# A change to a kernel

A Trainium2 kernel in Tile. Each change is traced through the code before it is run; then its result is given, and at the end why.

## The inputs

From the reference program:

~~~python
D_MODEL = 2048
BATCH = 1
SEQ = 256
DEPTH = 1
HEAD_DIM = 128
N_FOX = 6
N_SB = 6
N_MEM = 4
N_MEM_TOK = 256
D_FF = 5632
CONV_W = 3
BLOCK_Q = 128
N_BRANCH = 3
EPS = 1e-6
FOX_W = N_FOX * HEAD_DIM
SB_W = N_SB * HEAD_DIM
MEM_W = N_MEM * HEAD_DIM
IN_COLS = 3 * FOX_W + N_FOX + 3 * SB_W + MEM_W + N_BRANCH * D_MODEL
kernel_name = 'fox_stickbreak_memory_gated_hybrid'
_drawn_inputs = setup_inputs
def setup_inputs(seed: int = 0) -> dict:
    key = jax.random.key(seed)
    ks = jax.random.split(key, 24)
    f32 = jnp.float32
    nrm = lambda k, shape, fan_in: jax.random.normal(k, shape, f32) * (fan_in ** -0.5)
    gain = lambda k, shape: 1.0 + 0.05 * jax.random.normal(k, shape, f32)
    x = jax.random.normal(ks[0], (BATCH, SEQ, D_MODEL), f32)
    mem = jax.random.normal(ks[1], (BATCH, N_MEM_TOK, D_MODEL), f32)
    b_forget = (jnp.linspace(1.0, 6.0, N_FOX, dtype=f32)[None, :]
                + 0.1 * jax.random.normal(ks[4], (DEPTH, N_FOX), f32))
    return {
        'x': x,
        'mem': mem,
        'g_mix': gain(ks[2], (DEPTH, D_MODEL)),
        'w_in': nrm(ks[3], (DEPTH, D_MODEL, IN_COLS), D_MODEL),
        'b_forget': b_forget,
        'g_q_fox': gain(ks[5], (DEPTH, HEAD_DIM)),
        'g_k_fox': gain(ks[6], (DEPTH, HEAD_DIM)),
        'g_mem': gain(ks[7], (DEPTH, D_MODEL)),
        'w_mem_kv': nrm(ks[8], (DEPTH, D_MODEL, 2 * MEM_W), D_MODEL),
        'g_q_mem': gain(ks[9], (DEPTH, HEAD_DIM)),
        'g_k_mem': gain(ks[10], (DEPTH, HEAD_DIM)),
        'w_br_fox': nrm(ks[11], (DEPTH, FOX_W, D_MODEL), FOX_W),
        'w_br_sb': nrm(ks[12], (DEPTH, SB_W, D_MODEL), SB_W),
        'w_br_mem': nrm(ks[13], (DEPTH, MEM_W, D_MODEL), MEM_W),
        'b_gate': 0.01 * jax.random.normal(ks[14], (DEPTH, N_BRANCH, D_MODEL), f32),
        'w_out': nrm(ks[15], (DEPTH, D_MODEL, D_MODEL), D_MODEL),
        'g_ffn': gain(ks[16], (DEPTH, D_MODEL)),
        'w_up': nrm(ks[17], (DEPTH, D_MODEL, 2 * D_FF), D_MODEL),
        'conv_w': nrm(ks[18], (DEPTH, CONV_W, 2 * D_FF), CONV_W),
        'conv_b': 0.01 * jax.random.normal(ks[19], (DEPTH, 2 * D_FF), f32),
        'w_down': nrm(ks[20], (DEPTH, D_FF, D_MODEL), D_FF),
    }
def setup_inputs(seed=0):
    import zlib
    import numpy as np
    out = dict(_drawn_inputs(seed))
    spreads = {}
    factors = {'g_q_fox': 6.513,
     'g_k_fox': 7.273,
     'g_mem': 8.0,
     'g_q_mem': 8.0,
     'g_k_mem': 8.0,
     'b_gate': 8.0,
     'conv_b': 29.339,
     'g_ffn': 5.923}
    for name, (base, spread) in spreads.items():
        noise = np.random.default_rng([zlib.crc32(name.encode()), seed]).standard_normal(out[name].shape)
        drawn = base * np.exp(spread * noise) if base else spread * noise
        out[name] = __import__('jax').numpy.asarray(drawn.astype(out[name].dtype))
    for name, factor in factors.items():
        out[name] = (out[name] * factor).astype(out[name].dtype)
    return out
~~~

## The kernel

This version passes the check below.

~~~python
from collections import deque
from contextlib import ExitStack
import concourse.bass as bass
import concourse.tile as tile
from concourse import mybir
from concourse.masks import make_identity
from concourse._compat import with_exitstack
F32 = mybir.dt.float32
F32R = mybir.dt.float32r
AF = mybir.ActivationFunctionType
ALU = mybir.AluOpType
AX = mybir.AxisListType
P = 128
S = 256
NT = S // P
D = 2048
KT = D // P
HD = 128
N_FOX, N_SB, N_MEM = 6, 6, 4
FOX_W, SB_W, MEM_W = N_FOX * HD, N_SB * HD, N_MEM * HD
D_FF = 5632
FT = D_FF // P
EPS = 1e-6
SCALE = HD ** -0.5
NEG = -3.0e38
C_LOGIT = 3 * FOX_W
C_SB = C_LOGIT + N_FOX
C_MQ = C_SB + 3 * SB_W
C_GATE = C_MQ + MEM_W
PIECE = 1024
WBUFS = 4
SBUFS = 3
BLOCKS = 15
WINDOW = 2
@with_exitstack
def hybrid_block(
    ctx: ExitStack,
    tc: tile.TileContext,
    x: bass.AP,
    mem: bass.AP,
    g_mix: bass.AP,
    w_in: bass.AP,
    b_forget: bass.AP,
    g_q_fox: bass.AP,
    g_k_fox: bass.AP,
    g_mem: bass.AP,
    w_mem_kv: bass.AP,
    g_q_mem: bass.AP,
    g_k_mem: bass.AP,
    w_br_fox: bass.AP,
    w_br_sb: bass.AP,
    w_br_mem: bass.AP,
    b_gate: bass.AP,
    w_out: bass.AP,
    g_ffn: bass.AP,
    w_up: bass.AP,
    conv_w: bass.AP,
    conv_b: bass.AP,
    w_down: bass.AP,
    out: bass.AP,
):
    nc = tc.nc
    nc.scalar.preload_act_table_set("natural_log_exp_and_others")
    cst = ctx.enter_context(tc.tile_pool(name="cst", bufs=1))
    wp = ctx.enter_context(tc.tile_pool(name="wp", bufs=WBUFS))
    xt_pool = ctx.enter_context(tc.tile_pool(name="xt_pool", bufs=1))
    sm = ctx.enter_context(tc.tile_pool(name="sm", bufs=4))
    pp = ctx.enter_context(tc.tile_pool(name="pp", bufs=8, space=bass.MemoryType.PSUM))
    def bank(name):
        return pp.tile([P, 512], F32, tag="bank", name=name)
    waiting, active = deque(), []
    def later(gen):
        waiting.append(gen)
    def tick():
        while waiting and len(active) < WINDOW:
            active.append([waiting.popleft(), 0])
        for a in list(active):
            if a[1] > 0:
                a[1] -= 1
                continue
            try:
                a[1] = next(a[0]) or 0
            except StopIteration:
                active.remove(a)
    issued = set()
    def until(*names):
        while not issued.issuperset(names):
            yield
    def finish():
        while waiting or active:
            tick()
    def piece(src, a, n, name):
        raw = wp.tile([P, PIECE], F32, tag="raw", name=f"raw_{name}")
        hi = wp.tile([P, PIECE], F32R, tag="hi", bufs=SBUFS, name=f"hi_{name}")
        lo = wp.tile([P, PIECE], F32R, tag="lo", bufs=SBUFS, name=f"lo_{name}")
        m = a * n
        nc.sync.dma_start(raw[:, :m].rearrange("p (a n) -> p a n", a=a), src)
        nc.scalar.copy(hi[:, :m], raw[:, :m])
        nc.vector.tensor_tensor(lo[:, :m], raw[:, :m], hi[:, :m].bitcast(F32), ALU.subtract)
        return (
            hi[:, :m].rearrange("p (a n) -> p a n", a=a),
            lo[:, :m].rearrange("p (a n) -> p a n", a=a),
        )
    def product(x_of, w, nk, n0, n, name, before=None, first_step=2):
        ps = [bank(f"{name}_{t}") for t in range(NT)]
        wv = w.rearrange("(k p) n -> p k n", p=P)
        k = 0
        while k < nk:
            a = min(first_step if k < 2 else 2, nk - k)
            wh, wl = piece(wv[:, k : k + a, n0 : n0 + n], a, n, f"{name}_{k}")
            if before is not None:
                before(k)
            for j in range(a):
                first, last = k + j == 0, k + j == nk - 1
                xk = x_of(k + j)
                for t in range(NT):
                    xh = xk[:, t * P : (t + 1) * P]
                    xl = xk[:, S + t * P : S + (t + 1) * P]
                    o = ps[t][:, :n]
                    nc.tensor.matmul(o, lhsT=xh, rhs=wh[:, j, :], start=first, stop=False)
                    nc.tensor.matmul(o, lhsT=xl, rhs=wh[:, j, :], start=False, stop=False)
                    nc.tensor.matmul(o, lhsT=xh, rhs=wl[:, j, :], start=False, stop=last)
            tick()
            k += a
        return ps
    def split_to(dst, src, g=None):
        if g is None:
            nc.scalar.copy(dst[:, :S], src)
            nc.vector.tensor_tensor(dst[:, S:], src, dst[:, :S].bitcast(F32), ALU.subtract)
        else:
            nc.scalar.activation(dst[:, :S], src, AF.Copy, scale=g)
            nc.vector.scalar_tensor_tensor(
                dst[:, S:], src, g, dst[:, :S].bitcast(F32), ALU.mult, ALU.subtract
            )
    def transposed(dst, src, g, k, name):
        ps = bank(f"{name}_{k}")
        for j in range(2):
            for t in range(NT):
                nc.tensor.transpose(
                    ps[:, j * S + t * P : j * S + (t + 1) * P], src[:, t, (k + j) * P : (k + j + 1) * P], ident
                )
        for j in range(2):
            split_to(dst[:, k + j, :], ps[:, j * S : (j + 1) * S], g(k + j))
    ident = cst.tile([P, P], F32, name="ident")
    make_identity(nc, ident)
    xres = cst.tile([P, NT, D], F32, name="xres")
    xv = x[0].rearrange("(t p) d -> p t d", p=P)
    mv = mem[0].rearrange("(t p) d -> p t d", p=P)
    memres = xt_pool.tile([P, NT, D], F32, tag="xt", name="memres")
    def load_rows(q, srcs, name):
        n = sum(r for _, r in srcs)
        rows = cst.tile([n, P], F32, name=f"rows_{name}")
        at_row = 0
        for src, r in srcs:
            q.dma_start(rows[at_row : at_row + r, :], src)
            at_row += r
        return rows
    def to_columns(rows, dst, name):
        n = rows.shape[0]
        ps = bank(f"cols_{name}")
        nc.tensor.transpose(ps[:, :n], rows, ident[:n, :n])
        nc.vector.tensor_copy(dst, ps[:, :n])
    tiles_of = lambda g: g.rearrange("(k p) -> k p", p=P)
    def mem_piece(k):
        nc.sync.dma_start(memres[:, :, k * P : (k + 2) * P], mv[:, :, k * P : (k + 2) * P])
    rows_mem = load_rows(nc.scalar, [(tiles_of(g_mem[0]), KT)], "mem")
    mem_piece(0)
    rows_mix = load_rows(
        nc.scalar,
        [(tiles_of(g_mix[0]), KT), (tiles_of(g_ffn[0]), KT)] + [(g, 1) for g in (g_q_fox, g_k_fox, g_q_mem, g_k_mem)],
        "mix",
    )
    bfor = cst.tile([P, N_FOX], F32, name="bfor")
    nc.scalar.dma_start(bfor, b_forget[0].partition_broadcast(P))
    taps_rows = [load_rows(nc.scalar, [(tiles_of(r), 2 * FT)], f"taps{j}")
                 for j, r in enumerate((conv_w[0, 0], conv_w[0, 1], conv_w[0, 2], conv_b[0]))]
    ones = cst.tile([P, P], F32, name="ones")
    nc.gpsimd.memset(ones, 1.0)
    upto = cst.tile([P, P], F32, name="upto")
    nc.gpsimd.affine_select(
        upto, ones, pattern=[[1, P]], compare_op=ALU.is_ge, fill=0.0, base=0, channel_multiplier=-1
    )
    after = cst.tile([P, P], F32, name="after")
    nc.gpsimd.affine_select(
        after, ones, pattern=[[-1, P]], compare_op=ALU.is_gt, fill=0.0, base=0, channel_multiplier=1
    )
    qscale = cst.tile([P, 1], F32, name="qscale")
    nc.vector.memset(qscale, SCALE)
    gmem_c = cst.tile([P, KT], F32, name="gmem_c")
    to_columns(rows_mem, gmem_c, "mem")
    gmix_c = cst.tile([P, 2 * KT + 4], F32, name="gmix_c")
    gmem = lambda k: gmem_c[:, k : k + 1]
    gmix = lambda k: gmix_c[:, k : k + 1]
    gffn = lambda k: gmix_c[:, KT + k : KT + k + 1]
    gh = cst.tile([P, 4], F32, name="gh")
    taps = cst.tile([P, 4, 2 * FT], F32, name="taps")
    def constants():
        to_columns(rows_mix, gmix_c, "mix")
        for c, s in enumerate((SCALE, 1.0, SCALE, 1.0)):
            nc.vector.tensor_scalar_mul(gh[:, c : c + 1], gmix_c[:, 2 * KT + c : 2 * KT + c + 1], s)
        yield
        for j in range(4):
            to_columns(taps_rows[j], taps[:, j], f"taps{j}")
            yield
    def rsqrt_mean(dst, ss, n, count, name):
        a = sm.tile([P, 16], F32, tag="nwa", name=f"nwa_{name}")
        t = sm.tile([P, 16], F32, tag="nwt", name=f"nwt_{name}")
        y = sm.tile([P, 16], F32, tag="nwy", name=f"nwy_{name}")
        a, t, y = a[:, :n], t[:, :n], y[:, :n]
        nc.vector.tensor_scalar(a, ss, 1.0 / count, EPS, ALU.mult, ALU.add)
        nc.scalar.activation(t, a, AF.Ln)
        nc.scalar.activation(y, t, AF.Exp, scale=-0.5)
        nc.vector.tensor_tensor(t, y, y, ALU.mult)
        nc.vector.scalar_tensor_tensor(t, t, -0.5, a, ALU.mult, ALU.mult)
        nc.vector.scalar_tensor_tensor(dst, t, 1.5, y, ALU.add, ALU.mult)
    def square_part(ss, src, n, name):
        for t in range(NT):
            junk = sm.tile([P, 512], F32, tag="junk", bufs=2, name=f"junk_{name}_{t}_{n}")
            nc.scalar.activation(
                junk, src[:, t, n * 512 : (n + 1) * 512], AF.Square, accum_out=ss[:, t, n : n + 1]
            )
    def row_rstd(dst, ss, name):
        tot = sm.tile([P, NT], F32, tag="tot", name=f"tot_{name}")
        nc.vector.tensor_reduce(tot, ss, AX.X, ALU.add)
        rsqrt_mean(dst, tot, NT, D, name)
    rstd = cst.tile([P, NT], F32, name="rstd")
    rstd_m = cst.tile([P, NT], F32, name="rstd_m")
    rstd_f = cst.tile([P, NT], F32, name="rstd_f")
    ssm = cst.tile([P, NT, 4], F32, name="ssm")
    ssx = cst.tile([P, NT, 4], F32, name="ssx")
    ssf = cst.tile([P, NT, 4], F32, name="ssf")
    mix = ctx.enter_context(ExitStack())
    op = mix.enter_context(tc.tile_pool(name="op", bufs=1))
    bp = mix.enter_context(tc.tile_pool(name="bp", bufs=BLOCKS))
    gp = mix.enter_context(tc.tile_pool(name="gp", bufs=3))
    def block(name, dt=F32):
        return bp.tile([P, 1024], dt, tag="blk", name=name)
    def heads_of(b):
        return b.rearrange("p (h s) -> p h s", h=4)
    def rows_of(b):
        return b.rearrange("p (t n) -> p t n", t=NT)
    def plain_heads(ps, rs, name):
        y = rows_of(block(f"y_{name}"))
        for t in range(NT):
            nc.scalar.activation(y[:, t], ps[t], AF.Copy, scale=rs[:, t : t + 1])
        return y
    def norm_heads(ps, rs, name):
        y = plain_heads(ps, rs, name)
        ss = sm.tile([P, NT * 4], F32, tag="hss", name=f"hss_{name}")
        for t in range(NT):
            sq = sm.tile([P, 512], F32, tag="junk", bufs=2, name=f"sq_{name}_{t}")
            nc.scalar.activation(sq, y[:, t], AF.Square)
            nc.vector.tensor_reduce(
                ss[:, t * 4 : (t + 1) * 4], sq.rearrange("p (h d) -> p h d", h=4), AX.X, ALU.add
            )
        r = sm.tile([P, NT * 4], F32, tag="hr", name=f"hr_{name}")
        rsqrt_mean(r, ss, NT * 4, HD, name)
        for t in range(NT):
            yt = y[:, t].rearrange("p (h d) -> p h d", h=4)
            nc.vector.tensor_tensor(
                yt, yt, r[:, t * 4 : (t + 1) * 4].unsqueeze(2).to_broadcast([P, 4, HD]), ALU.mult
            )
        return y
    def heads_T(y, dst, gs, delay, name):
        yield delay
        for pr in range(2):
            ps = bank(f"hT_{name}_{pr}")
            for j in range(2):
                for t in range(NT):
                    h = 2 * pr + j
                    nc.tensor.transpose(
                        ps[:, j * S + t * P : j * S + (t + 1) * P], y[:, t, h * HD : (h + 1) * HD], ident
                    )
            out_v = dst[:, 2 * pr : 2 * pr + 2].rearrange("p h s -> p (h s)")
            if gs[pr] is None:
                nc.vector.tensor_copy(out_v, ps)
            else:
                nc.vector.tensor_scalar(out_v, ps, gs[pr], None, ALU.mult)
            if pr == 0:
                yield
        issued.add(name)
    memT = op.tile([P, KT, 2 * S], F32R, tag="ot", name="memT")
    transposed(memT, memres, gmem, 0, "mT")
    def next_mem(k):
        if k == 0:
            for kk in range(2, KT, 2):
                mem_piece(kk)
        if k % 2 == 0 and k + 2 < KT:
            transposed(memT, memres, gmem, k + 2, "mT")
    def mem_squares():
        for j in range(4):
            yield 1
            square_part(ssm, memres, j, "m")
        row_rstd(rstd_m, ssm, "m")
    later(mem_squares())
    ps = product(lambda k: memT[:, k], w_mem_kv[0], KT, 0, MEM_W, "mk", before=next_mem, first_step=1)
    for j in range(4):
        c = slice(j * 512, (j + 1) * 512)
        nc.sync.dma_start(xres[:, :, c], xv[:, :, c])
    finish()
    kmT = heads_of(block("kmT"))
    y = norm_heads(ps, rstd_m, "mk")
    xT = xt_pool.tile([P, KT, 2 * S], F32R, tag="xt", name="xT")
    def x_parts():
        for k in range(0, KT, 2):
            transposed(xT, xres, gmix, k, "xT")
            yield
        for j in range(4):
            square_part(ssx, xres, j, "x")
            yield
        row_rstd(rstd, ssx, "x")
    later(constants())
    later(heads_T(y, kmT, (gh[:, 3:4], gh[:, 3:4]), 2, "mk"))
    tick()
    later(x_parts())
    ps = product(lambda k: memT[:, k], w_mem_kv[0], KT, MEM_W, MEM_W, "mv")
    vm = rows_of(block("vm"))
    for t in range(NT):
        nc.scalar.activation(vm[:, t], ps[t], AF.Copy, scale=rstd_m[:, t : t + 1])
    proj = lambda n0, n, name: product(lambda k: xT[:, k], w_in[0], KT, n0, n, name)
    oT = op.tile([P, N_FOX + N_SB + N_MEM, 2 * S], F32R, tag="ot", name="oT")
    def softmax_rows(dst, src, name):
        nm = sm.tile([P, 1], F32, tag="nm", name=f"nm_{name}")
        nc.vector.tensor_reduce(nm, src, AX.X, ALU.max, negate=True)
        rs = sm.tile([P, 1], F32, tag="rs", name=f"rs_{name}")
        nc.scalar.activation(dst, src, AF.Exp, bias=nm, accum_out=rs)
        nc.vector.reciprocal(rs, rs)
        nc.vector.tensor_scalar(dst, dst, rs, None, ALU.mult)
    def weighted(pT, v, h, oh, o):
        c = slice((h % 4) * HD, (h % 4 + 1) * HD)
        vh = v[h // 4]
        nc.tensor.matmul(o[:, :S], lhsT=vh[:, 0, c], rhs=pT[:, :S], start=True, stop=False)
        nc.tensor.matmul(o[:, P:S], lhsT=vh[:, 1, c], rhs=pT[:, S : S + P], start=False, stop=True)
        split_to(oT[:, oh, :], o[:, :S])
    ps = proj(C_MQ, MEM_W, "mq")
    finish()
    qm = heads_of(block("qm"))
    y = norm_heads(ps, rstd, "mq")
    later(heads_T(y, qm, (gh[:, 2:3], gh[:, 2:3]), 2, "mq"))
    def mem_head(h):
        yield from until("mk", "mq")
        b = block(f"sm_{h}")
        s = b[:, : NT * S].rearrange("p (i s) -> p i s", i=NT)
        pT = b[:, NT * S :].rearrange("p (j s) -> p j s", j=NT)
        sp = bank(f"spm_{h}")
        for i in range(NT):
            nc.tensor.matmul(
                sp[:, i * S : (i + 1) * S], lhsT=qm[:, h, i * P : (i + 1) * P], rhs=kmT[:, h], start=True, stop=True
            )
        for i in range(NT):
            softmax_rows(s[:, i], sp[:, i * S : (i + 1) * S], f"m{h}_{i}")
        yield 2
        tp = bank(f"tpm_{h}")
        for i in range(NT):
            for j in range(NT):
                nc.tensor.transpose(tp[:, j * S + i * P : j * S + (i + 1) * P], s[:, i, j * P : (j + 1) * P], ident)
        nc.vector.tensor_copy(b[:, NT * S :], tp)
        yield
        for j in range(NT):
            nc.tensor.matmul(
                sp[:, :S], lhsT=vm[:, j, h * HD : (h + 1) * HD], rhs=pT[:, j], start=j == 0, stop=j == NT - 1
            )
        split_to(oT[:, N_FOX + N_SB + h, :], sp[:, :S])
    qk = [None] * 3
    vf = [None] * 2
    for c in range(3):
        ps = proj(c * 512, 512, f"f{c}")
        qk[c] = heads_of(block(f"qk_fox{c}"))
        y = norm_heads(ps, rstd, f"f{c}")
        gs = [gh[:, 0:1] if 4 * c + 2 * pr < N_FOX else gh[:, 1:2] for pr in range(2)]
        if c == 0:
            for h in range(N_MEM):
                later(mem_head(h))
        later(heads_T(y, qk[c], gs, 2, f"f{c}"))
    ps = proj(1536, 512, "f3")
    vf[0] = rows_of(block("vf0"))
    for t in range(NT):
        nc.scalar.activation(vf[0][:, t], ps[t], AF.Copy, scale=rstd[:, t : t + 1])
    ps = proj(2048, 262, "f4")
    vf[1] = rows_of(block("vf1"))
    fl = cst.tile([P, NT, N_FOX], F32, name="fl")
    for t in range(NT):
        nc.scalar.activation(vf[1][:, t, :256], ps[t][:, :256], AF.Copy, scale=rstd[:, t : t + 1])
        nc.vector.scalar_tensor_tensor(
            fl[:, t], ps[t][:, 256:262], rstd[:, t : t + 1], bfor, ALU.mult, ALU.add
        )
    lf = cst.tile([P, NT, N_FOX], F32, name="lf")
    ab = cst.tile([P, NT, N_FOX], F32, name="ab")
    cq = cst.tile([P, NT, N_FOX], F32, name="cq")
    nc.scalar.activation(ab, fl, AF.Abs)
    nc.scalar.activation(ab, ab, AF.Exp, scale=-1.0)
    nc.scalar.activation(ab, ab, AF.Ln, bias=1.0)
    nc.vector.scalar_tensor_tensor(lf, fl, 0.0, ab, ALU.min, ALU.subtract)
    def running_sums():
        yield 1
        cps = bank("cps")
        nc.tensor.matmul(cps[:, :N_FOX], lhsT=upto, rhs=lf[:, 0], start=True, stop=True)
        nc.tensor.matmul(cps[:, 8 : 8 + N_FOX], lhsT=ones, rhs=lf[:, 0], start=True, stop=False)
        nc.tensor.matmul(cps[:, 8 : 8 + N_FOX], lhsT=upto, rhs=lf[:, 1], start=False, stop=True)
        nc.vector.tensor_copy(cq[:, 0], cps[:, :N_FOX])
        nc.vector.tensor_copy(cq[:, 1], cps[:, 8 : 8 + N_FOX])
        issued.add("sums")
    def fox_head(h):
        yield from until("sums", "f0", "f1", "f2")
        q, k = qk[h // 4][:, h % 4], qk[(N_FOX + h) // 4][:, (N_FOX + h) % 4]
        b = block(f"fx_{h}")
        cb = b[:, :S].rearrange("p (j s) -> p j s", j=NT)
        ck = b[:, S : 2 * S]
        s = (b[:, 2 * S : 2 * S + P], b[:, 2 * S + P : 3 * S + P])
        pT = b[:, : 3 * P]
        nc.vector.tensor_copy(cb, cq[:, :, h : h + 1].to_broadcast([P, NT, P]))
        yield
        A = bank(f"fa_{h}")
        B = bank(f"fb_{h}")
        for j in range(NT):
            nc.tensor.matmul(A[:, j * P : (j + 1) * P], lhsT=cb[:, j], rhs=ident, start=True, stop=True)
        nc.tensor.matmul(B[:, :P], lhsT=q[:, :P], rhs=k[:, :P], start=True, stop=True)
        nc.tensor.matmul(A[:, S:], lhsT=q[:, P:], rhs=k, start=True, stop=True)
        nc.scalar.copy(ck, A[:, :S])
        for i, sp in enumerate((B[:, :P], A[:, S:])):
            nk = (i + 1) * P
            nc.vector.scalar_tensor_tensor(s[i], sp, cq[:, i, h : h + 1], ck[:, :nk], ALU.add, ALU.subtract)
            nc.gpsimd.affine_select(
                s[i][:, nk - P :], s[i][:, nk - P :], pattern=[[-1, P]], compare_op=ALU.is_ge,
                fill=NEG, base=0, channel_multiplier=1,
            )
            softmax_rows(s[i], s[i], f"f{h}_{i}")
        yield 2
        tp = B[:, P:]
        nc.tensor.transpose(tp[:, :P], s[0], ident)
        nc.tensor.transpose(tp[:, P : 2 * P], s[1][:, :P], ident)
        nc.tensor.transpose(tp[:, 2 * P :], s[1][:, P:], ident)
        nc.vector.tensor_copy(pT, tp)
        yield
        weighted(pT, vf, h, h, A)
    later(running_sums())
    for h in range(N_FOX):
        later(fox_head(h))
    qs = [None] * 3
    vs = [None] * 2
    for c in range(3):
        ps = proj(C_SB + c * 512, 512, f"s{c}")
        qs[c] = heads_of(block(f"qk_sb{c}"))
        y = plain_heads(ps, rstd, f"s{c}")
        gs = [qscale if 4 * c + 2 * pr < N_SB else None for pr in range(2)]
        later(heads_T(y, qs[c], gs, 0, f"s{c}"))
    ps = proj(C_SB + 1536, 512, "s3")
    vs[0] = rows_of(block("vs0"))
    for t in range(NT):
        nc.scalar.activation(vs[0][:, t], ps[t], AF.Copy, scale=rstd[:, t : t + 1])
    ps = proj(C_SB + 2048, 256, "s4")
    vs[1] = rows_of(block("vs1"))
    for t in range(NT):
        nc.scalar.activation(vs[1][:, t, :256], ps[t][:, :256], AF.Copy, scale=rstd[:, t : t + 1])
    W3 = 3 * P
    def diagonal(a):
        for c in (0, S):
            nc.gpsimd.affine_select(
                a[:, c : c + P], a[:, c : c + P], pattern=[[1, P]], compare_op=ALU.is_gt,
                fill=0.0, base=0, channel_multiplier=-1,
            )
    def sb_head(h):
        yield from until("s0", "s1", "s2")
        q, k = qs[h // 4][:, h % 4], qs[(N_SB + h) // 4][:, (N_SB + h) % 4]
        b = block(f"sb_{h}")
        lb, l1 = b[:, :W3], b[:, W3 : 2 * W3]
        Z = bank(f"z_{h}")
        z = Z[:, :W3]
        nc.tensor.matmul(z[:, :S], lhsT=k[:, :P], rhs=q, start=True, stop=True)
        nc.tensor.matmul(z[:, S:], lhsT=k[:, P:], rhs=q[:, P:], start=True, stop=True)
        nc.scalar.activation(lb, z, AF.Abs)
        nc.scalar.activation(lb, lb, AF.Exp, scale=-1.0)
        nc.scalar.activation(lb, lb, AF.Ln, bias=1.0)
        nc.vector.scalar_tensor_tensor(lb, z, 0.0, lb, ALU.min, ALU.subtract)
        nc.vector.tensor_tensor(l1, lb, z, ALU.subtract)
        diagonal(l1)
        yield 2
        r = bank(f"r_{h}")
        nc.tensor.matmul(r[:, :S], lhsT=after, rhs=l1[:, :S], start=True, stop=False)
        nc.tensor.matmul(r[:, P:S], lhsT=ones, rhs=l1[:, S:], start=False, stop=True)
        nc.tensor.matmul(r[:, S:W3], lhsT=after, rhs=l1[:, S:], start=True, stop=True)
        nc.vector.tensor_tensor(lb, lb, r[:, :W3], ALU.add)
        nc.scalar.activation(lb, lb, AF.Exp)
        diagonal(lb)
        yield 1
        weighted(lb, vs, h, N_FOX + h, Z)
    for h in range(N_SB):
        later(sb_head(h))
    mT = [None] * (KT // 2)
    branches = ((w_br_fox, 0, N_FOX, 0), (w_br_mem, N_FOX + N_SB, N_MEM, 2), (w_br_sb, N_FOX, N_SB, 1))
    def merged_T(acc, n):
        yield 1
        for pr in range(2):
            m = block(f"mT_{n}_{pr}", F32R).rearrange("p (j s) -> p j s", j=2)
            tp = bank(f"mt_{n}_{pr}")
            for j in range(2):
                for t in range(NT):
                    c = (2 * pr + j) * P
                    nc.tensor.transpose(tp[:, j * S + t * P : j * S + (t + 1) * P], acc[:, t, c : c + P], ident)
            for j in range(2):
                split_to(m[:, j], tp[:, j * S : (j + 1) * S])
            mT[2 * n + pr] = m
            yield
    for n in range(4):
        n0 = n * 512
        gate = []
        for b in range(3):
            bg = gp.tile([P, 512], F32, tag="bg", name=f"bg_{n}_{b}")
            nc.sync.dma_start(bg, b_gate[0, b, n0 : n0 + 512].partition_broadcast(P))
            ps = proj(C_GATE + b * D + n0, 512, f"g{n}_{b}")
            g = rows_of(block(f"g_{n}_{b}"))
            for t in range(NT):
                nc.vector.scalar_tensor_tensor(g[:, t], ps[t], rstd[:, t : t + 1], bg, ALU.mult, ALU.add)
            if n > 0:
                nc.scalar.activation(g, g, AF.Sigmoid)
            gate.append(g)
        if n == 0:
            finish()
            for g in gate:
                nc.scalar.activation(g, g, AF.Sigmoid)
        acc = rows_of(block(f"acc_{n}"))
        for i, (w, k0, nk, b) in enumerate(branches):
            ps = product(lambda k: oT[:, k0 + k], w[0], nk, n0, 512, f"b{n}_{b}")
            for t in range(NT):
                g = gate[b]
                if i == 0:
                    nc.vector.tensor_tensor(acc[:, t], g[:, t], ps[t], ALU.mult)
                else:
                    nc.vector.tensor_tensor(g[:, t], g[:, t], ps[t], ALU.mult)
                    nc.vector.tensor_tensor(acc[:, t], acc[:, t], g[:, t], ALU.add)
        later(merged_T(acc, n))
    hT = xt_pool.tile([P, KT, 2 * S], F32R, tag="xt", name="hT")
    rb = cst.tile([P, NT, P], F32, name="rb")
    rbc = cst.tile([P, S], F32, name="rbc")
    def hidden_T(n):
        yield
        transposed(hT, xres, gffn, 4 * n, "hT")
        transposed(hT, xres, gffn, 4 * n + 2, "hT")
        square_part(ssf, xres, n, "f")
        yield
        if n == 3:
            row_rstd(rstd_f, ssf, "f")
            nc.vector.tensor_copy(rb, rstd_f.unsqueeze(2).to_broadcast([P, NT, P]))
            yield 2
            rp = bank("rp")
            for t in range(NT):
                nc.tensor.matmul(rp[:, t * P : (t + 1) * P], lhsT=rb[:, t], rhs=ident, start=True, stop=True)
            nc.vector.tensor_copy(rbc, rp[:, :S])
    for n in range(4):
        c = slice(n * 512, (n + 1) * 512)
        ps = product(lambda k: mT[k // 2][:, k % 2], w_out[0], KT, n * 512, 512, f"o{n}")
        for t in range(NT):
            nc.vector.tensor_tensor(xres[:, t, c], xres[:, t, c], ps[t], ALU.add)
        later(hidden_T(n))
    mix.close()
    ff = ctx.enter_context(tc.tile_pool(name="ff", bufs=2))
    aT = ff.tile([P, FT, 2 * S], F32R, bufs=1, name="aT")
    upv = w_up[0].rearrange("(k p) n -> p k n", p=P)
    pads = []
    def padded():
        for i in range(2):
            u = ff.tile([P, S + 2], F32, bufs=1, name=f"u_{i}")
            nc.vector.memset(u[:, 0:2], 0.0)
            pads.append(u)
    ys = {}
    def conv(ps, f, s):
        if not pads:
            padded()
        ct = s * FT + f
        cr = ff.tile([P, S], F32, tag="cr", bufs=2, name=f"cr_{f}_{s}")
        nc.scalar.copy(cr, ps[:, S:])
        u = pads[f % 2]
        nc.vector.tensor_tensor(cr, cr, ps[:, :S], ALU.add)
        nc.vector.tensor_tensor(u[:, 2:], cr, rbc, ALU.mult)
        y = ff.tile([P, S], F32, tag="y", bufs=6, name=f"y_{f}_{s}")
        tap = lambda j: taps[:, j, ct : ct + 1]
        nc.scalar.activation(y, u[:, 2:], AF.Identity, scale=tap(2), bias=tap(3))
        nc.vector.scalar_tensor_tensor(y, u[:, 1 : S + 1], tap(1), y, ALU.mult, ALU.add)
        nc.vector.scalar_tensor_tensor(y, u[:, 0:S], tap(0), y, ALU.mult, ALU.add)
        if s == 0:
            nc.scalar.activation(y, y, AF.Silu)
            ys[f] = y
        else:
            g = ys.pop(f)
            nc.vector.tensor_tensor(g, g, y, ALU.mult)
            split_to(aT[:, f, :], g)
        return
        yield
    for f0 in range(0, FT, 4):
        for s in range(2):
            ps = [bank(f"u{f0 + i}_{s}") for i in range(4)]
            c0 = s * D_FF + f0 * P
            for k in range(0, KT, 2):
                hi, lo = piece(upv[:, k : k + 2, c0 : c0 + 512], 2, 512, f"u{f0}_{s}_{k}")
                for j in range(2):
                    first, last = k + j == 0, k + j == KT - 1
                    for i in range(4):
                        c = slice(i * P, (i + 1) * P)
                        nc.tensor.matmul(ps[i], lhsT=hi[:, j, c], rhs=hT[:, k + j, :], start=first, stop=False)
                        nc.tensor.matmul(
                            ps[i][:, :S], lhsT=lo[:, j, c], rhs=hT[:, k + j, :S], start=False, stop=last
                        )
                tick()
            for i in range(4):
                later(conv(ps[i], f0 + i, s))
    ov = out[0].rearrange("(t p) d -> p t d", p=P)
    for n in range(4):
        c = slice(n * 512, (n + 1) * 512)
        ps = product(lambda k: aT[:, k], w_down[0], FT, n * 512, 512, f"d{n}")
        for t in range(NT):
            o = sm.tile([P, 512], F32, tag="junk", bufs=2, name=f"o_{n}_{t}")
            nc.vector.tensor_tensor(o, xres[:, t, c], ps[t], ALU.add)
            nc.scalar.dma_start(ov[:, t, c], o)
_INS = [
    'x', 'mem', 'g_mix', 'w_in', 'b_forget', 'g_q_fox', 'g_k_fox', 'g_mem', 'w_mem_kv', 'g_q_mem', 'g_k_mem',
    'w_br_fox', 'w_br_sb', 'w_br_mem', 'b_gate', 'w_out', 'g_ffn', 'w_up', 'conv_w', 'conv_b', 'w_down',
]
_OUTS = [((1, 256, 2048), 'float32')]
def kernel(**inputs):
    import numpy as _np
    import concourse.bacc as _bacc
    import concourse.tile as _tile
    from concourse import mybir as _mybir
    from concourse.bass_utils import run_bass_kernel_spmd as _run
    nc = _bacc.Bacc("TRN2", target_bir_lowering=False, num_devices=1)
    arrays, args = {}, []
    for name in _INS:
        a = _np.ascontiguousarray(inputs[name])
        arrays[f"in_{name}_dram"] = a
        args.append(nc.dram_tensor(f"in_{name}_dram", a.shape, _mybir.dt.from_np(a.dtype), kind="ExternalInput").ap())
    for i, (shape, dtype) in enumerate(_OUTS):
        dt = _mybir.dt.from_np(_np.dtype(dtype))
        args.append(nc.dram_tensor(f"out_{i}_dram", shape, dt, kind="ExternalOutput").ap())
    with _tile.TileContext(nc) as tc:
        hybrid_block(tc, *args)
    r = _run(nc, [arrays], core_ids=[0])
    got = tuple(r.results[0][f"out_{i}_dram"] for i in range(len(_OUTS)))
    return got[0]
~~~

## The check

Each version is built for the chip and then run in the instruction-level simulator with its race detector on. The run must end, and the outputs must be finite and agree with the reference within bounds. A version can fail by a data race, a semaphore race, a deadlock, NaN or inf, wrong values, a read of memory that it has not written, or a refusal by the build. The simulator fills memory that was never written with NaN and refuses most reads of bytes that still belong to an earlier tile. Tile gives a tile its slot at its first write; tiles of one tag take their slots in the order in which the code first writes them, while other ready work may be reordered; a deadlock over slots is found when the kernel is built. The race detector takes semaphore waits and drains, with what follows from them, as order. Queue order serves between TensorE's matmuls and transposes, except in the row-tile case below; on another engine it does not order a compute instruction's write after an earlier compute instruction's read, whatever the distance. It also counts as data races, when nothing orders them, two engines on one PSUM bank and 32-partition quadrant, reads included; two matmuls from different row tiles of one tiling mode into one bank and quadrant; and two Pool instructions in which different Q7 cores both read or both write the same 16 partitions, the cores being counted from each operand's start partition. A wait on an engine's compute instruction covers its earlier compute instructions. Most reads of SBUF or PSUM bytes last written under another tensor's name are refused, padding included.

## Change 1, to the kernel above

~~~diff
--- before.py
+++ after.py
@@ -29,8 +29,9 @@
 C_GATE = C_MQ + MEM_W
 PIECE = 1024
 WBUFS = 4
-SBUFS = 3
-BLOCKS = 15
+SBUFS = 4
+PINNED = 16
+BLOCKS = 14
 WINDOW = 2
 @with_exitstack
 def hybrid_block(
@@ -89,14 +90,18 @@
     def finish():
         while waiting or active:
             tick()
+    pinned = [True]
+    def pin(ins):
+        if pinned[0]:
+            tc.keep_in_program_order(ins)
     def piece(src, a, n, name):
         raw = wp.tile([P, PIECE], F32, tag="raw", name=f"raw_{name}")
         hi = wp.tile([P, PIECE], F32R, tag="hi", bufs=SBUFS, name=f"hi_{name}")
         lo = wp.tile([P, PIECE], F32R, tag="lo", bufs=SBUFS, name=f"lo_{name}")
         m = a * n
         nc.sync.dma_start(raw[:, :m].rearrange("p (a n) -> p a n", a=a), src)
-        nc.scalar.copy(hi[:, :m], raw[:, :m])
-        nc.vector.tensor_tensor(lo[:, :m], raw[:, :m], hi[:, :m].bitcast(F32), ALU.subtract)
+        pin(nc.scalar.copy(hi[:, :m], raw[:, :m]))
+        pin(nc.vector.tensor_tensor(lo[:, :m], raw[:, :m], hi[:, :m].bitcast(F32), ALU.subtract))
         return (
             hi[:, :m].rearrange("p (a n) -> p a n", a=a),
             lo[:, :m].rearrange("p (a n) -> p a n", a=a),
@@ -110,16 +115,18 @@
             wh, wl = piece(wv[:, k : k + a, n0 : n0 + n], a, n, f"{name}_{k}")
             if before is not None:
                 before(k)
-            for j in range(a):
+            order = [(j, t) for j in range(a) for t in range(NT)]
+            if k + a == nk:
+                order.sort(key=lambda jt: jt[1])
+            for j, t in order:
                 first, last = k + j == 0, k + j == nk - 1
                 xk = x_of(k + j)
-                for t in range(NT):
-                    xh = xk[:, t * P : (t + 1) * P]
-                    xl = xk[:, S + t * P : S + (t + 1) * P]
-                    o = ps[t][:, :n]
-                    nc.tensor.matmul(o, lhsT=xh, rhs=wh[:, j, :], start=first, stop=False)
-                    nc.tensor.matmul(o, lhsT=xl, rhs=wh[:, j, :], start=False, stop=False)
-                    nc.tensor.matmul(o, lhsT=xh, rhs=wl[:, j, :], start=False, stop=last)
+                xh = xk[:, t * P : (t + 1) * P]
+                xl = xk[:, S + t * P : S + (t + 1) * P]
+                o = ps[t][:, :n]
+                nc.tensor.matmul(o, lhsT=xh, rhs=wh[:, j, :], start=first, stop=False)
+                nc.tensor.matmul(o, lhsT=xl, rhs=wh[:, j, :], start=False, stop=False)
+                nc.tensor.matmul(o, lhsT=xh, rhs=wl[:, j, :], start=False, stop=last)
             tick()
             k += a
         return ps
@@ -128,9 +135,11 @@
             nc.scalar.copy(dst[:, :S], src)
             nc.vector.tensor_tensor(dst[:, S:], src, dst[:, :S].bitcast(F32), ALU.subtract)
         else:
-            nc.scalar.activation(dst[:, :S], src, AF.Copy, scale=g)
-            nc.vector.scalar_tensor_tensor(
-                dst[:, S:], src, g, dst[:, :S].bitcast(F32), ALU.mult, ALU.subtract
+            pin(nc.scalar.activation(dst[:, :S], src, AF.Copy, scale=g))
+            pin(
+                nc.vector.scalar_tensor_tensor(
+                    dst[:, S:], src, g, dst[:, :S].bitcast(F32), ALU.mult, ALU.subtract
+                )
             )
     def transposed(dst, src, g, k, name):
         ps = bank(f"{name}_{k}")
@@ -159,21 +168,13 @@
         n = rows.shape[0]
         ps = bank(f"cols_{name}")
         nc.tensor.transpose(ps[:, :n], rows, ident[:n, :n])
-        nc.vector.tensor_copy(dst, ps[:, :n])
+        pin(nc.vector.tensor_copy(dst, ps[:, :n]))
     tiles_of = lambda g: g.rearrange("(k p) -> k p", p=P)
     def mem_piece(k):
         nc.sync.dma_start(memres[:, :, k * P : (k + 2) * P], mv[:, :, k * P : (k + 2) * P])
     rows_mem = load_rows(nc.scalar, [(tiles_of(g_mem[0]), KT)], "mem")
     mem_piece(0)
-    rows_mix = load_rows(
-        nc.scalar,
-        [(tiles_of(g_mix[0]), KT), (tiles_of(g_ffn[0]), KT)] + [(g, 1) for g in (g_q_fox, g_k_fox, g_q_mem, g_k_mem)],
-        "mix",
-    )
     bfor = cst.tile([P, N_FOX], F32, name="bfor")
-    nc.scalar.dma_start(bfor, b_forget[0].partition_broadcast(P))
-    taps_rows = [load_rows(nc.scalar, [(tiles_of(r), 2 * FT)], f"taps{j}")
-                 for j, r in enumerate((conv_w[0, 0], conv_w[0, 1], conv_w[0, 2], conv_b[0]))]
     ones = cst.tile([P, P], F32, name="ones")
     nc.gpsimd.memset(ones, 1.0)
     upto = cst.tile([P, P], F32, name="upto")
@@ -195,12 +196,24 @@
     gh = cst.tile([P, 4], F32, name="gh")
     taps = cst.tile([P, 4, 2 * FT], F32, name="taps")
     def constants():
+        yield 4
+        rows_mix = load_rows(
+            nc.sync,
+            [(tiles_of(g_mix[0]), KT), (tiles_of(g_ffn[0]), KT)]
+            + [(g, 1) for g in (g_q_fox, g_k_fox, g_q_mem, g_k_mem)],
+            "mix",
+        )
+        nc.sync.dma_start(bfor, b_forget[0].partition_broadcast(P))
+        taps_rows = block("taps_rows")[: 2 * FT, : 4 * P].rearrange("c (j p) -> c j p", p=P)
+        nc.sync.dma_start(taps_rows[:, :3], conv_w[0].rearrange("j (c p) -> c j p", p=P))
+        nc.sync.dma_start(taps_rows[:, 3], tiles_of(conv_b[0]))
+        yield 2
         to_columns(rows_mix, gmix_c, "mix")
         for c, s in enumerate((SCALE, 1.0, SCALE, 1.0)):
             nc.vector.tensor_scalar_mul(gh[:, c : c + 1], gmix_c[:, 2 * KT + c : 2 * KT + c + 1], s)
         yield
         for j in range(4):
-            to_columns(taps_rows[j], taps[:, j], f"taps{j}")
+            to_columns(taps_rows[:, j], taps[:, j], f"taps{j}")
             yield
     def rsqrt_mean(dst, ss, n, count, name):
         a = sm.tile([P, 16], F32, tag="nwa", name=f"nwa_{name}")
@@ -216,8 +229,10 @@
     def square_part(ss, src, n, name):
         for t in range(NT):
             junk = sm.tile([P, 512], F32, tag="junk", bufs=2, name=f"junk_{name}_{t}_{n}")
-            nc.scalar.activation(
-                junk, src[:, t, n * 512 : (n + 1) * 512], AF.Square, accum_out=ss[:, t, n : n + 1]
+            tc.keep_in_program_order(
+                nc.scalar.activation(
+                    junk, src[:, t, n * 512 : (n + 1) * 512], AF.Square, accum_out=ss[:, t, n : n + 1]
+                )
             )
     def row_rstd(dst, ss, name):
         tot = sm.tile([P, NT], F32, tag="tot", name=f"tot_{name}")
@@ -280,43 +295,69 @@
                 yield
         issued.add(name)
     memT = op.tile([P, KT, 2 * S], F32R, tag="ot", name="memT")
-    transposed(memT, memres, gmem, 0, "mT")
-    def next_mem(k):
-        if k == 0:
-            for kk in range(2, KT, 2):
-                mem_piece(kk)
-        if k % 2 == 0 and k + 2 < KT:
-            transposed(memT, memres, gmem, k + 2, "mT")
-    def mem_squares():
-        for j in range(4):
-            yield 1
-            square_part(ssm, memres, j, "m")
-        row_rstd(rstd_m, ssm, "m")
-    later(mem_squares())
-    ps = product(lambda k: memT[:, k], w_mem_kv[0], KT, 0, MEM_W, "mk", before=next_mem, first_step=1)
-    for j in range(4):
-        c = slice(j * 512, (j + 1) * 512)
-        nc.sync.dma_start(xres[:, :, c], xv[:, :, c])
-    finish()
-    kmT = heads_of(block("kmT"))
-    y = norm_heads(ps, rstd_m, "mk")
-    xT = xt_pool.tile([P, KT, 2 * S], F32R, tag="xt", name="xT")
-    def x_parts():
-        for k in range(0, KT, 2):
-            transposed(xT, xres, gmix, k, "xT")
-            yield
+    xT = None
+    def x_piece(k):
+        nc.sync.dma_start(xres[:, :, k * P : (k + 2) * P], xv[:, :, k * P : (k + 2) * P])
+    def x_squares():
         for j in range(4):
             square_part(ssx, xres, j, "x")
             yield
         row_rstd(rstd, ssx, "x")
-    later(constants())
-    later(heads_T(y, kmT, (gh[:, 3:4], gh[:, 3:4]), 2, "mk"))
-    tick()
-    later(x_parts())
-    ps = product(lambda k: memT[:, k], w_mem_kv[0], KT, MEM_W, MEM_W, "mv")
+    kv = [[bank(f"kv_{c}_{t}") for t in range(NT)] for c in range(2)]
+    kvw = w_mem_kv[0].rearrange("(k p) n -> p k n", p=P)
+    def kv_part(k, c, wh, wl):
+        for t in range(NT):
+            xh, xl = memT[:, k, t * P : (t + 1) * P], memT[:, k, S + t * P : S + (t + 1) * P]
+            o = kv[c][t]
+            nc.tensor.matmul(o, lhsT=xh, rhs=wh, start=k == 0, stop=False)
+            nc.tensor.matmul(o, lhsT=xl, rhs=wh, start=False, stop=False)
+            nc.tensor.matmul(o, lhsT=xh, rhs=wl, start=False, stop=k == KT - 1)
+    for k in range(KT):
+        if k == 0:
+            halves = []
+            for c in range(2):
+                halves.append(piece(kvw[:, :1, c * 512 : (c + 1) * 512], 1, 512, f"kv0_{c}"))
+                if c == 0:
+                    transposed(memT, memres, gmem, 0, "mT")
+                    mem_piece(2)
+        else:
+            wh, wl = piece(kvw[:, k : k + 1, :], 1, 1024, f"kv{k}")
+            halves = [(wh[:, :, c * 512 : (c + 1) * 512], wl[:, :, c * 512 : (c + 1) * 512]) for c in range(2)]
+        pinned[0] = k < PINNED
+        if k == 0:
+            kv_part(k, 0, halves[0][0][:, 0], halves[0][1][:, 0])
+        if k == 1:
+            for kk in (4, 6):
+                mem_piece(kk)
+        if 2 <= k < 6:
+            mem_piece(2 * k + 4)
+        if k == 3:
+            later(constants())
+        if 5 <= k < 9:
+            square_part(ssm, memres, k - 5, "m")
+        if k >= 6:
+            if k < 14:
+                x_piece(2 * (k - 6))
+        if k < 7:
+            transposed(memT, memres, gmem, 2 * k + 2, "mT")
+        if k == 9:
+            row_rstd(rstd_m, ssm, "m")
+            xT = xt_pool.tile([P, KT, 2 * S], F32R, tag="xt", name="xT")
+        if k >= 9:
+            transposed(xT, xres, gmix, 2 * (k - 9), "xT")
+        for c in range(1 if k == 0 else 0, 2):
+            kv_part(k, c, halves[c][0][:, 0], halves[c][1][:, 0])
+        tick()
+    transposed(xT, xres, gmix, 14, "xT")
+    while waiting or active:
+        tick()
+    kmT = heads_of(block("kmT"))
+    y = norm_heads(kv[0], rstd_m, "mk")
     vm = rows_of(block("vm"))
     for t in range(NT):
-        nc.scalar.activation(vm[:, t], ps[t], AF.Copy, scale=rstd_m[:, t : t + 1])
+        nc.scalar.activation(vm[:, t], kv[1][t], AF.Copy, scale=rstd_m[:, t : t + 1])
+    later(x_squares())
+    later(heads_T(y, kmT, (gh[:, 3:4], gh[:, 3:4]), 2, "mk"))
     proj = lambda n0, n, name: product(lambda k: xT[:, k], w_in[0], KT, n0, n, name)
     oT = op.tile([P, N_FOX + N_SB + N_MEM, 2 * S], F32R, tag="ot", name="oT")
     def softmax_rows(dst, src, name):
@@ -413,7 +454,7 @@
         A = bank(f"fa_{h}")
         B = bank(f"fb_{h}")
         for j in range(NT):
-            nc.tensor.matmul(A[:, j * P : (j + 1) * P], lhsT=cb[:, j], rhs=ident, start=True, stop=True)
+            nc.tensor.transpose(A[:, j * P : (j + 1) * P], cb[:, j], ident)
         nc.tensor.matmul(B[:, :P], lhsT=q[:, :P], rhs=k[:, :P], start=True, stop=True)
         nc.tensor.matmul(A[:, S:], lhsT=q[:, P:], rhs=k, start=True, stop=True)
         nc.scalar.copy(ck, A[:, :S])
@@ -544,7 +585,7 @@
             yield 2
             rp = bank("rp")
             for t in range(NT):
-                nc.tensor.matmul(rp[:, t * P : (t + 1) * P], lhsT=rb[:, t], rhs=ident, start=True, stop=True)
+                nc.tensor.transpose(rp[:, t * P : (t + 1) * P], rb[:, t], ident)
             nc.vector.tensor_copy(rbc, rp[:, :S])
     for n in range(4):
         c = slice(n * 512, (n + 1) * 512)
@@ -609,8 +650,12 @@
         ps = product(lambda k: aT[:, k], w_down[0], FT, n * 512, 512, f"d{n}")
         for t in range(NT):
             o = sm.tile([P, 512], F32, tag="junk", bufs=2, name=f"o_{n}_{t}")
-            nc.vector.tensor_tensor(o, xres[:, t, c], ps[t], ALU.add)
-            nc.scalar.dma_start(ov[:, t, c], o)
+            parts = 2 if n == 3 and t == NT - 1 else 1
+            for i in range(parts):
+                w = 512 // parts
+                oc, xc = slice(i * w, (i + 1) * w), slice(n * 512 + i * w, n * 512 + (i + 1) * w)
+                nc.vector.tensor_tensor(o[:, oc], xres[:, t, xc], ps[t][:, oc], ALU.add)
+                nc.scalar.dma_start(ov[:, t, xc], o[:, oc])
 _INS = [
     'x', 'mem', 'g_mix', 'w_in', 'b_forget', 'g_q_fox', 'g_k_fox', 'g_mem', 'w_mem_kv', 'g_q_mem', 'g_k_mem',
     'w_br_fox', 'w_br_sb', 'w_br_mem', 'b_gate', 'w_out', 'g_ffn', 'w_up', 'conv_w', 'conv_b', 'w_down',
~~~

### Trace

1. The hunks in order.
 - Constants: `SBUFS` 3→4, new `PINNED = 16`, `BLOCKS` 15→14. Touches tags `hi`, `lo`, `blk`.
 - `pin` and `tc.keep_in_program_order` on the piece copies/subtracts, `split_to` with `g`, `to_columns` and `square_part`.
 - `product`: the last step's matmuls are sorted by `t`. Two PSUM banks per product.
 - The up-front loads of `rows_mix`, `bfor` and the taps rows go. They move into `constants()`, which now starts with `yield 4` and has `yield 2` before `to_columns(rows_mix, gmix_c, "mix")`. The taps rows sit in one `blk` slot.
 - The two memory products and `x_parts` become one loop of 16 `k` with four `kv` banks. `memT` and all of `xT` but its last piece are filled inside it.
 - `fox_head` and `hidden_T`: matmul by `ident` becomes a transpose.
 - The last output tile is stored in two halves.

2. SBUF space. `wp` is now 12 × 4096 = 49152 bytes per partition, 8192 more.
 - `cst`: `xres` 16384; `ident`, `rows_mem`, `rows_mix`, `ones`, `upto`, `after` 6 × 512 = 3072; `taps` 1408; `rb` and `rbc` 2048; small ones about 768. Total about 23680.
 - `xt_pool` 32768 and `sm` about 5504. The base is about 111104.
 - Mix phase: 32768 + 14 × 4096 + 6144 = 96256, giving 207360.
 - FFN phase: `aT` 44 × 2048 = 90112, pads 2112, `cr` 2048, `y` 6144, together 100416, giving 211520.
 - The Trainium skill's SBUF page leaves 224 − 16 = about 208 KiB. Both fit, the second by a little over 1 KiB.

3. Pinning. `pinned[0] = k < PINNED` for `k` in 0..15 is always true, so the flag stays true to the end. What `tc.keep_in_program_order` does inside is not in the printed lines. By its name it asks for an order that the code already writes, so the question becomes whether the code's own order is sound.

4. `product`. In a final step of `a = 2` the order is (0,0), (1,0), (0,1), (1,1). Each `t` has its own bank `ps[t]`. `first` holds only at `k + j == 0`, and `last` at `j = 1` for each `t`, after that bank's other matmuls. The accumulation of each bank is complete. Closed.

5. `memres` and `memT`, by trip.
 - `mem_piece(0)` precedes the loop; trip 0 issues piece 2, trip 1 issues 4 and 6, trips 2..5 issue 8, 10, 12, 14.
 - `transposed(memT, memres, gmem, 2 * k + 2, "mT")` reads piece 2 at `k = 0`, 4 at `k = 1`, 8 at `k = 3`, 14 at `k = 6`. Each was issued in the same or an earlier trip.
 - `kv_part` at trip 15 reads `memT[:, 15]`, written at trip 6.
 - `gmem_c` is written by `to_columns(rows_mem, gmem_c, "mem")` before the loop. Closed.

6. Slot `xt`, one buffer. `xT` takes the slot of `memres` at trip 9. The last reads of `memres` are the transposes of trip 6 and `square_part(ssm, memres, k - 5, "m")` at trips 5..8. All come earlier in the code, so the slot can be released. Closed.

7. `xres`. `x_piece(2 * (k - 6))` runs in trips 6..13, giving pieces 0..14. `transposed(xT, xres, gmix, 2 * (k - 9), "xT")` reads piece 0 at trip 9 and 12 at trip 15; piece 14 is read after the loop. The data arrive in order.

8. The other operand of that transpose is the scale `gmix(k)`, which is `gmix_c[:, k : k + 1]`. Who writes `gmix_c`, and at which trip? The only writer is `to_columns(rows_mix, gmix_c, "mix")` in `constants()`, queued by `if k == 3: later(constants())`. The generator advances only in `tick()`, once at the end of each trip:
 - trip 3: `active.append([waiting.popleft(), 0])`, then in the same tick `next` reaches `yield 4`; the count is 4.
 - trips 4, 5, 6, 7: `a[1] -= 1`, with counts 3, 2, 1, 0.
 - trip 8: `next` issues the loads of `rows_mix`, `bfor` and the taps, then `yield 2`.
 - trips 9 and 10: counts 1, 0.
 - trip 11: `next` issues `to_columns(rows_mix, gmix_c, "mix")`.
 
 Trip 9 calls `transposed(xT, xres, gmix, 0, "xT")` before its `tick()`. That runs `nc.scalar.activation(dst[:, :S], src, AF.Copy, scale=g)` with `g = gmix_c[:, 0:1]`. Trips 10 and 11 do the same with columns 2–3 and 4–5, again before the write at the end of trip 11. Six columns are read ahead of the tile's first write.

9. Could something run the generator earlier? `later` only appends. `piece`, `transposed`, `kv_part` and `square_part` contain no `tick()`. The queue is otherwise empty, since `mem_squares` is gone and `x_squares` is queued after the loop. `while waiting or active: tick()` also follows the loop. No path advances it sooner.

10. Could reordering save it? Dependencies come from the code's access order. At trip 9 no write to `gmix_c` has been traced, so the reads have no producer to wait for; the later write would be ordered after those reads. The earlier code had `constants()` queued and ticked ahead of `x_parts`, so its write came before. Here the scale is read from bytes that nothing has written, in both the ScalarE activation and the VectorE `scalar_tensor_tensor`.

11. Taps rows. The block view is `[:88, :512]` split into four rows of 128. `taps_rows[:, :3]` and `taps_rows[:, 3]` write all 88 × 4 × 128 values before `to_columns(taps_rows[:, j], ...)` reads them. `bfor` is written at trip 8 and first read with `f4`. Closed.

12. PSUM in the loop. Four `kv` banks are held, leaving four for the `mT`, `xT` and `cols` tiles. Each of those is written and then read by the following copies, so it frees in program order. Start and stop per `kv` bank are at `k == 0` and `k == KT - 1`, with no second group in the bank. Closed.

13. The transposes in `fox_head` and `hidden_T` give `cb.T` and `rb.T`, the same values as `lhsT.T @ ident`, fp32 into fp32 PSUM. In bank `A` the later `start=True` matmul clears bits, not data, as the Trainium skill's PSUM page states, so columns 0–255 keep their values. The split store covers 0–255 and 256–511 of `o`, each half written before its DMA. Closed.

14. The live count of `blk` at 14 slots depends on generator overlap across many products and is not formed here; it concerns code after trip 9.

15. Weighing. The one certain fault is the early read of `gmix_c` at trips 9, 10 and 11. It holds on every schedule, because the write is traced after the reads. The kind should be a read of memory that was never written. If that read were let through, NaN in `xT` would be the sight of it, which ranks second. A build refusal over a tile with no writer is a lesser possibility. The forecast is a failure by reading unwritten memory.

Verdict before the run: it reads memory that it has not written, or goes out of bounds (chance of passing: 3 in 100).

### Result

The version read memory that it had not written, or went out of bounds.

~~~text
RuntimeError: Attempt to read data for sbuf tensor gmix_c_94 (id: 16) accessed memory that's uninitialized
~~~

## Trying a fix

Step 8 found this fault: `gmix_c` in the message is the tile whose columns are the scales of the trip 9 `transposed` call. Its write must be issued by trip 8's `tick()`, three ticks sooner. The initial `yield 4` holds those ticks, so its delay is where to mend.

~~~diff
--- before.py
+++ after.py
@@ -197,5 +197,5 @@
     taps = cst.tile([P, 4, 2 * FT], F32, name="taps")
     def constants():
-        yield 4
+        yield 1
         rows_mix = load_rows(
             nc.sync,
~~~

With `yield 1`, the generator starts in trip 3, issues the loads in trip 5 and calls `to_columns` for `gmix_c` in trip 8, ahead of every `xT` read. The taps columns follow in trips 9 to 12. One extra PSUM bank beside four `kv` banks fits, and a count of the `blk` tiles peaks near 11 of 14. The thin SBUF margin and the unprinted ordering call are the remaining risks. Chance of passing: 88 in 100.

The patched version passed the check.

The run confirms that writing `gmix_c` in trip 8 clears the refusal and that the patched version builds and agrees with the reference; it was not run on a chip. The patch cures the fault. It gives up three trips of the late start: the rows load in trip 5, ahead of the first `x_piece`, not in trip 8. Queuing `constants()` at trip 0 with `yield 4` kept would place the write in the same trip.

## Why change 1 failed

The deciding rule comes from the code and the refused read: a read traced before the tile's first write has no producer to wait for. In the starting kernel `later(constants())` and a `tick()` stood before `later(x_parts())`, so the scales were written in the code before any `xT` read. A chip would be harmed too (not run): nothing makes those reads wait, so unrelated SBUF bytes would scale `xT`.

The trace in hindsight. Step 8 decided it, with step 9 ruling out an earlier tick and step 10 any rescue by reordering. Step 3 rested on the unseen inside of `tc.keep_in_program_order`, and step 14 left the live count of the 14 `blk` slots open. The patched version keeps `BLOCKS = 14` and `PINNED = 16`, so those doubts are settled for its build and simulation, as is the space sum of step 2. The trace named no independent second fault; the NaN of step 15 would have been the same fault and was not seen.

To carry over. When a constant's load moves into a generator that advances by ticks, count the trips to its first write and compare them with the first reader, direct readers outside the generator included.
